# A change to a kernel

A Trainium2 kernel in Tile for eight cores. Each change is traced through the code before it is run; then its result is given, and at the end why.

## The reference

~~~python
import jax, jax.numpy as jnp
from jax import lax
import numpy as np
D_MODEL = 1024
BATCH = 1
SEQ = 128
DEPTH = 1
DEC_BATCH = 1
DEC_SEQ = 1024
PAST_LEN = 128
GRID_W = 64
CHUNK = 128
D_G = 1024
G_HEADS = 8
G_DIM = D_G // G_HEADS
D_RNN = 1024
LRU_HEADS = 16
LRU_DIM = D_RNN // LRU_HEADS
CONV_W = 4
CONV_PAD_L = 2
LRU_C = 8.0
D_FF = 4 * D_MODEL
N_MOD = 6
EPS = 1e-6
SPLITS = [D_G, 2 * D_G, 2 * D_G + D_RNN, 2 * D_G + 2 * D_RNN, 2 * D_G + 2 * D_RNN + D_MODEL]
IN_COLS = 2 * D_G + 2 * D_RNN + 2 * D_MODEL
kernel_name = "hybrid_gmlp_rglru_diffusion_step"
def _rmsnorm(x, g):
    xf = x.astype(jnp.float32)
    y = xf * lax.rsqrt(jnp.mean(xf * xf, axis=-1, keepdims=True) + EPS)
    return (y * g.astype(jnp.float32)).astype(x.dtype)
def _centred_dwconv(x, w, b):
    L = x.shape[1]
    xp = jnp.pad(x, ((0, 0), (CONV_PAD_L, CONV_W - 1 - CONV_PAD_L), (0, 0)))
    y = xp[:, 0:L] * w[0]
    for k in range(1, CONV_W):
        y = y + xp[:, k:k + L] * w[k]
    return y + b
def _lru_combine(e1, e2):
    a1, b1 = e1
    a2, b2 = e2
    return a1 * a2, a2 * b1 + b2
def _scan_dir(a, bx, h0, reverse):
    a_cum, h_zero = lax.associative_scan(_lru_combine, (a, bx), axis=1, reverse=reverse)
    return h_zero + a_cum * h0[:, None, :]
def _sgu(u, v, g_sgu, w_sp, b_sp):
    B, L, _ = v.shape
    vn = _rmsnorm(v, g_sgu).reshape(B, L // CHUNK, CHUNK, G_HEADS, G_DIM)
    s = jnp.einsum('gqp,bnpgc->bnqgc', w_sp, vn) + b_sp.T[None, None, :, :, None]
    return u * s.reshape(B, L, D_G)
def _rglru(xr, h0_f, h0_b, conv_w, conv_b, w_ra, b_ra, w_ri, b_ri, lam):
    B, L, _ = xr.shape
    xc = _centred_dwconv(xr, conv_w, conv_b)
    xh = xc.reshape(B, L, LRU_HEADS, LRU_DIM)
    r = jax.nn.sigmoid((jnp.einsum('blhi,dhij->bldhj', xh, w_ra).reshape(B, L, 2, D_RNN) + b_ra).astype(jnp.float32))
    ig = jax.nn.sigmoid((jnp.einsum('blhi,dhij->bldhj', xh, w_ri).reshape(B, L, 2, D_RNN) + b_ri).astype(jnp.float32))
    log_a = -LRU_C * r * jax.nn.softplus(-lam.astype(jnp.float32))
    a = jnp.exp(log_a)
    bx = jnp.sqrt(jnp.maximum(-jnp.expm1(2.0 * log_a), 1e-12)) * ig * xc.astype(jnp.float32)[:, :, None, :]
    h_f = _scan_dir(a[:, :, 0], bx[:, :, 0], h0_f, False)
    h_b = _scan_dir(a[:, :, 1], bx[:, :, 1], h0_b, True)
    return h_f + h_b, h_f[:, -1], h_b[:, 0]
def _layer(x, c_vec, h0_f, h0_b, p):
    mod = (jax.nn.silu(c_vec) @ p['w_ada'] + p['b_ada'])[:, None, :]
    sh1, sc1, g1, sh2, sc2, g2 = jnp.split(mod, N_MOD, axis=-1)
    h = _rmsnorm(x, p['g_pre_mix']) * (1.0 + sc1) + sh1
    z = h @ p['w_in']
    u, v, xr, gr, ga, gb = jnp.split(z, SPLITS, axis=-1)
    y_g = _sgu(jax.nn.gelu(u), jax.nn.gelu(v), p['g_sgu'], p['w_sp'], p['b_sp'])
    h_rnn, hf, hb = _rglru(xr, h0_f, h0_b, p['conv_w'], p['conv_b'], p['w_ra'], p['b_ra'],
                           p['w_ri'], p['b_ri'], p['lam'])
    y_r = h_rnn.astype(x.dtype) * jax.nn.gelu(gr)
    merged = jax.nn.sigmoid(ga) * (y_g @ p['w_br_g']) + jax.nn.sigmoid(gb) * (y_r @ p['w_br_r'])
    x = x + g1 * _rmsnorm(merged @ p['w_out'], p['g_post_mix'])
    h = _rmsnorm(x, p['g_pre_mlp']) * (1.0 + sc2) + sh2
    f = jnp.square(jax.nn.relu(h @ p['w_ff1'])) @ p['w_ff2']
    x = x + g2 * _rmsnorm(f, p['g_post_mlp'])
    return x, hf, hb
def setup_float32(seed: int = 0) -> dict:
    key = jax.random.key(0)
    ks = jax.random.split(key, 32)
    nrm = lambda k, s, sc: jax.random.normal(k, s, jnp.float32) * sc
    p_lam = jax.random.uniform(ks[20], (DEPTH, 2, D_RNN), jnp.float32, 0.9, 0.999)
    return {
        'x_prompt': nrm(ks[0], (BATCH, SEQ, D_MODEL), 1.0),
        'x_sample': nrm(ks[1], (DEC_BATCH, DEC_SEQ, D_MODEL), 1.0),
        'state_lru': nrm(ks[2], (DEC_BATCH, DEPTH, 2, D_RNN), 0.5),
        'c': nrm(ks[3], (DEC_BATCH, D_MODEL), 1.0),
        'c_ctx': nrm(ks[4], (D_MODEL,), 1.0),
        'w_ada': nrm(ks[5], (DEPTH, D_MODEL, N_MOD * D_MODEL), 0.5 * D_MODEL ** -0.5),
        'b_ada': nrm(ks[6], (DEPTH, N_MOD * D_MODEL), 0.01),
        'g_pre_mix': 1.0 + nrm(ks[7], (DEPTH, D_MODEL), 0.05),
        'g_post_mix': 1.0 + nrm(ks[8], (DEPTH, D_MODEL), 0.05),
        'g_pre_mlp': 1.0 + nrm(ks[9], (DEPTH, D_MODEL), 0.05),
        'g_post_mlp': 1.0 + nrm(ks[10], (DEPTH, D_MODEL), 0.05),
        'w_in': nrm(ks[11], (DEPTH, D_MODEL, IN_COLS), D_MODEL ** -0.5),
        'g_sgu': 1.0 + nrm(ks[12], (DEPTH, D_G), 0.05),
        'w_sp': nrm(ks[13], (DEPTH, G_HEADS, CHUNK, CHUNK), CHUNK ** -0.5),
        'b_sp': 1.0 + nrm(ks[14], (DEPTH, G_HEADS, CHUNK), 0.05),
        'conv_w': nrm(ks[15], (DEPTH, CONV_W, D_RNN), CONV_W ** -0.5),
        'conv_b': nrm(ks[16], (DEPTH, D_RNN), 0.01),
        'w_ra': nrm(ks[17], (DEPTH, 2, LRU_HEADS, LRU_DIM, LRU_DIM), LRU_DIM ** -0.5),
        'b_ra': nrm(ks[18], (DEPTH, 2, D_RNN), 0.1),
        'w_ri': nrm(ks[19], (DEPTH, 2, LRU_HEADS, LRU_DIM, LRU_DIM), LRU_DIM ** -0.5),
        'b_ri': nrm(ks[21], (DEPTH, 2, D_RNN), 0.1),
        'lam': jnp.log(p_lam) - jnp.log1p(-p_lam),
        'w_br_g': nrm(ks[22], (DEPTH, D_G, D_MODEL), D_G ** -0.5),
        'w_br_r': nrm(ks[23], (DEPTH, D_RNN, D_MODEL), D_RNN ** -0.5),
        'w_out': nrm(ks[24], (DEPTH, D_MODEL, D_MODEL), D_MODEL ** -0.5),
        'w_ff1': nrm(ks[25], (DEPTH, D_MODEL, D_FF), D_MODEL ** -0.5),
        'w_ff2': nrm(ks[26], (DEPTH, D_FF, D_MODEL), D_FF ** -0.5),
    }
def reference_float32(x_prompt, x_sample, state_lru, c, c_ctx, w_ada, b_ada, g_pre_mix, g_post_mix,
              g_pre_mlp, g_post_mlp, w_in, g_sgu, w_sp, b_sp, conv_w, conv_b, w_ra, b_ra,
              w_ri, b_ri, lam, w_br_g, w_br_r, w_out, w_ff1, w_ff2):
    y_prompt = x_prompt
    y_sample = x_sample
    B_ctx = x_prompt.shape[0]
    zeros_h = jnp.zeros((B_ctx, D_RNN), jnp.float32)
    ctx_states = []
    for l in range(DEPTH):
        p = {
            'w_ada': w_ada[l], 'b_ada': b_ada[l], 'g_pre_mix': g_pre_mix[l], 'g_post_mix': g_post_mix[l],
            'g_pre_mlp': g_pre_mlp[l], 'g_post_mlp': g_post_mlp[l], 'w_in': w_in[l], 'g_sgu': g_sgu[l],
            'w_sp': w_sp[l], 'b_sp': b_sp[l], 'conv_w': conv_w[l], 'conv_b': conv_b[l],
            'w_ra': w_ra[l], 'b_ra': b_ra[l], 'w_ri': w_ri[l], 'b_ri': b_ri[l], 'lam': lam[l],
            'w_br_g': w_br_g[l], 'w_br_r': w_br_r[l], 'w_out': w_out[l],
            'w_ff1': w_ff1[l], 'w_ff2': w_ff2[l],
        }
        y_prompt, hf, hb = _layer(y_prompt, c_ctx[None, :], zeros_h, zeros_h, p)
        ctx_states.append(jnp.stack([hf, hb], axis=1).astype(x_prompt.dtype))
        h0 = state_lru[:, l].astype(jnp.float32)
        y_sample, _, _ = _layer(y_sample, c, h0[:, 0], h0[:, 1], p)
    new_state_lru = jnp.stack(ctx_states, axis=1)
    return (y_prompt, y_sample, new_state_lru)
_drawn_inputs = setup_float32
def setup_float32(seed=0):
    import zlib
    import numpy as np
    out = dict(_drawn_inputs(seed))
    spreads = {}
    factors = {'state_lru': 7.429,
     'g_post_mix': 4.33,
     'g_pre_mlp': 3.628,
     'g_post_mlp': 4.108,
     'g_sgu': 7.947,
     'b_sp': 8.0,
     'b_ra': 2.868}
    for name, (base, spread) in spreads.items():
        noise = np.random.default_rng([zlib.crc32(name.encode()), seed]).standard_normal(out[name].shape)
        drawn = base * np.exp(spread * noise) if base else spread * noise
        out[name] = __import__('jax').numpy.asarray(drawn.astype(out[name].dtype))
    for name, factor in factors.items():
        out[name] = (out[name] * factor).astype(out[name].dtype)
    return out
def setup_inputs():
    return {k: jnp.asarray(v).astype(jnp.bfloat16) for k, v in setup_float32(0).items()}
def reference(**inputs):
    out = reference_float32(**{k: v.astype(jnp.float32) for k, v in inputs.items()})
    return jax.tree.map(lambda v: v.astype(jnp.bfloat16), out)
~~~

## The kernel

This version passes the check below. Parts that the changes do not touch are left out, as marked.

~~~python
from contextlib import ExitStack
from concourse import mybir, bass
from concourse.libnrt import PhysicalAddress, get_dma_mask_from_physical, logical_to_physical_core_id
from concourse.masks import make_identity
BF = mybir.dt.bfloat16
F32 = mybir.dt.float32
AF = mybir.ActivationFunctionType
OP = mybir.AluOpType
ET = mybir.EngineType
AX = ("core_a", "core_b", "hbm")
EPS = 1e-6
def input_shard_spec():
    return {
        "c": (None, AX),
        "c_ctx": (AX,),
        "w_ada": (None, AX, None),
        "state_lru": (None, None, None, AX),
        "g_sgu": (None, AX),
        "w_sp": (None, AX, None, None),
        "b_sp": (None, AX, None),
        "conv_w": (None, None, AX),
        "conv_b": (None, AX),
# ... lines 23 to 30 left out
def kernel(tc, ins, outs):
    nc = tc.nc
    P = 128
    NO = 144
    NH = (64, 80)
    HL = ((0, 64), (64, 144))
    FL = ((0, 88), (88, 144))
    pid = nc.partition_id()
    SYNC = mybir.DependencyInfo(mybir.DependencyClass.Sync, mybir.DependencyReason.DATA)
    xp, xsamp = ins["x_prompt"][0], ins["x_sample"][0]
    out_p, out_s, out_st = outs[0][0], outs[1][0], outs[2][0, 0]
    with ExitStack() as es:
        cst = es.enter_context(tc.sbuf_pool(name="cst", bufs=1))
        big = es.enter_context(tc.sbuf_pool(name="big", bufs=1))
        ps = es.enter_context(tc.psum_pool(name="ps", bufs=1))
        def zbank(dt=F32, name="zb"):
            return ps.tile([P, 512 if dt == F32 else 1024], dt, name=name, tag="z", bufs=6)
        def sbank(shape, dt=F32, name="sbk"):
            return ps.tile(shape, dt, name=name, tag="s", bufs=2)
        sx_all = cst.tile([P, 8, 2], F32, name="sx_all")
        ss_all = cst.tile([P, 8, 9], F32, name="ss_all")
        ag_all = cst.tile([P, 8, 2, NO], BF, name="ag_all")
        yg_all = cst.tile([P, 8, NO], BF, name="yg_all")
        yr_all = cst.tile([P, 8, NO], BF, name="yr_all")
        h2p = [cst.tile([P, 8, n], BF, name=f"h2p{i}") for i, n in enumerate(NH)]
        fr = [cst.tile([P, 8, hi - lo], BF, name=f"fr{i}") for i, (lo, hi) in enumerate(FL)]
        st_all = cst.tile([2, 8, P], BF, name="st_all")
        tok_all = cst.tile([P, 8, 1], F32, name="tok_all")
        wbr2 = [big.tile([P, 8, 1024], BF, name=f"wb{i}") for i in range(2)]
        wbg, wbr = wbr2
        mod1_all = wbr[:, :, 0:64].bitcast(F32)
        mod2_all = wbr[:, :, 64:192].bitcast(F32)
# ... lines 63 to 66 left out
        sems = list(cc.sems)
        es.enter_context(tc.manual_schedule(engines={ET.PE, ET.Activation, ET.DVE, ET.Pool, ET.SP}))
        def allgather(dst, src, sem, pat="R p f -> S p R f"):
            inc = cc.remote_dma_broadcast_einops(dst[:], src[:], remote_sem=sem, repeat=pat)
            cc.wait_inc(sem, inc, acquire=[dst[:]])
        def alltoall(dst, src, sem, pat="R p S f -> S p R f"):
            inc = cc.remote_dma_broadcast_einops(dst[:], src[:], remote_sem=sem, rearrange=pat)
            cc.wait_inc(sem, inc, acquire=[dst[:]])
        def arms():
            for arm in tc.SwitchCoreId([ET.Pool], n=128):
                me = arm.logical % 8
                def target(r):
                    pd = logical_to_physical_core_id(arm.logical - me + r, arm.node_id_4 & 1, trn_type="TRN2")
                    pa = PhysicalAddress.from_phys(pd)
                    return dict(pid=pa.pnc, routing_id=pa.rid, dma_engine_mask=get_dma_mask_from_physical(arm.pa.phys, pd))
                yield me, target
        def to_partner(dst, src, sem):
            for me, target in arms():
                cc.remote_dma(dst[:], src, remote_sem=sem, **target(me ^ 1))
            cc.wait_inc(sem, 16, acquire=[dst[:]])
        chain = []
        def bigload(out, in_, depth=3, after=None):
            d = nc.sync.dma_start(out=out, in_=in_)
            if len(chain) >= depth:
                tc.add_manual_dep(d.ins, chain[-depth].ins.name, SYNC, reason="load depth")
            if after is not None:
                tc.add_manual_dep(d.ins, after.ins.name, SYNC, reason="leave the queues to the exchange")
            chain.append(d)
        U, V, XR, GR, GA, GB = range(6)
        rvc = cst.tile([4, P], BF, name="rvc")
        rvb = cst.tile([56, P], BF, name="rvb")
        rv2 = cst.tile([11, P], BF, name="rv2")
        rv3 = cst.tile([24, P], BF, name="rv3", tag="rvb")
# ... lines 100 to 103 left out
        ada1 = [big.tile([P, 1024], BF, name=f"ada1{m}", tag=f"w{6 + m}") for m in range(2)]
# ... lines 105 to 108 left out
        xt = big.tile([P, 9, 1024], BF, name="xt", tag="xt")
        xo_row = big.tile([P, 1024], BF, name="xo_row", tag="th2")
        nc.sync.dma_start(out=xo_row[:], in_=xsamp[bass.ds(pid * 128, 128), :])
        nc.sync.dma_start(out=xt[:, 8], in_=xp)
        XS = xsamp.rearrange("(i p) d -> p i d", p=P)
        wsrc = ins["w_in"][0].rearrange("(k p) n -> p k n", p=P)
        win = [big.tile([P, 8, P], BF, name=f"win{m}", tag=f"w{m}") for m in range(6)]
        def load_w(m):
            bigload(win[m][:], wsrc[:, :, bass.ds(pid * 128 + m * 1024, 128)])
# ... lines 118 to 123 left out
        xo_rowp = big.tile([16, 1024], BF, name="xo_rowp", tag="th3")
        bigload(xo_rowp[:], xp[bass.ds(pid * 16, 16), :])
        load_w(GA)
        ada2 = big.tile([P, 4096], BF, name="ada2", tag="ada2")
# ... lines 128 to 134 left out
        def load_br(t, nm):
            src = ins[nm][0].rearrange("(k p) n -> p k n", p=P)
            for h in range(4):
                bigload(t[:, 2 * h:2 * h + 2], src[:, 2 * h:2 * h + 2])
        load_br(wbg, "w_br_g")
        wout = [big.tile([P, 1024], BF, name=f"wout{k}", tag=f"w{k}") for k in (6, 7)]
        ident = cst.tile([P, P], BF, name="ident")
        make_identity(nc, ident[:])
        ones = cst.tile([P, P], BF, name="ones")
        nc.vector.memset(ones[:], 1.0)
        mhalf = cst.tile([P, 16], F32, name="mhalf")
        nc.vector.memset(mhalf[:], -0.5)
        epst = cst.tile([P, 1], F32, name="epst")
        nc.vector.memset(epst[:], EPS)
        wblk = cst.tile([P, 4, P], BF, name="wblk")
        nc.vector.memset(wblk[:], 0.0)
        rowt = cst.tile([P, 256], BF, name="rowt")
        nc.vector.memset(rowt[:], 0.0)
        xrb = big.tile([P, 1158], BF, name="xrb", tag="xrb")
# ... lines 154 to 161 left out
        warm = cst.tile([P, 1], F32, name="warm")
        tpc = sbank([P, 4], BF, "tpc")
        nc.tensor.transpose(tpc[:], rvc[:], ident[0:4, 0:4])
        v4 = cst.tile([P, 4], F32, name="v4")
        nc.vector.tensor_copy(v4[:], tpc[:])
        thc = cst.tile([P, 2], F32, name="thc")
        nc.scalar.activation(thc[:], v4[:, 0:2], AF.Tanh, scale=0.5)
        lam = v4[:, 2:4]
        sp = cst.tile([P, 8], F32, name="sp")
        nc.vector.tensor_scalar(sp[:, 0:2], lam, -1.0, None, OP.mult)
        tch = cst.tile([P, 2], F32, name="tch")
        nc.vector.scalar_tensor_tensor(tch[:], thc[:], 1.0, v4[:, 0:2], OP.add, OP.mult)
        nc.vector.tensor_tensor(sp[:, 2:4], lam, sp[:, 0:2], OP.min)
        scT = cst.tile([P, 2], BF, name="scT")
# ... lines 176 to 180 left out
        v1 = cst.tile([P, 56], F32, name="v1")
        nc.vector.tensor_copy(v1[:], tpb[:])
        cs = cst.tile([P, 2], F32, name="cs")
        ncs = cst.tile([P, 2], F32, name="ncs")
        def modpart(w, n, dst):
            for t in range(n):
                nc.tensor.matmul(dst[:, 2 * t:2 * t + 2], lhsT=w(t), rhs=scT[:], start=True, stop=True, skip_group_check=True)
        pm1 = sbank([P, 32], name="pm1")
        modpart(lambda t: ada1[t // 8][:, 128 * (t % 8):128 * (t % 8) + 128], 16, pm1)
        m1p = cst.tile([P, 32], F32, name="m1p", tag="mp")
        nc.vector.tensor_copy(m1p[:], pm1[:])
        allgather(mod1_all, m1p, sems[0])
        ssx = cst.tile([P, 3], F32, name="ssx")
        rsx = cst.tile([P, 9], F32, name="rsx")
        junk = big.tile([P, 2, 1024], BF, name="junk", tag="L5")
# ... lines 196 to 205 left out
        wsp = cst.tile([P, P], BF, name="wsp", tag="wsp")
# ... lines 207 to 209 left out
        xo = big.tile([P, 8, NO], BF, name="xo")
# ... lines 211 to 222 left out
        v2 = cst.tile([P, 35], F32, name="v2")
# ... lines 224 to 226 left out
        hS = big.tile([P, 8, 1152], BF, name="hS", tag="hS")
        xs = [big.tile([P, 2, 1024], BF, name=f"xs{j}", tag=f"L{j}") for j in range(5)]
        def xst(i):
            return xs[i // 2][:, i % 2]
        def scale_x(i, act=False):
            if act:
                nc.scalar.activation(xst(i), xt[:, i], AF.Copy, scale=rsx[:, i:i + 1])
            else:
                nc.vector.tensor_scalar(xst(i), xt[:, i], rsx[:, i:i + 1], None, OP.mult)
        A1 = cst.tile([P, 8, 2], F32, name="A1")
        m1 = cst.tile([P, 16, 2], F32, name="m1", tag="ms")
        def evict(k, lo, hi, c, src, act):
            if act:
                nc.scalar.activation(hS[:, k, lo:hi], src, AF.Identity, scale=A1[:, k, c:c + 1], bias=m1[:, k, c:c + 1])
            else:
                nc.vector.tensor_scalar(hS[:, k, lo:hi], src, A1[:, k, c:c + 1], m1[:, k, c:c + 1], OP.mult, OP.add)
        def modsum(dst, src, o):
            nc.vector.tensor_reduce(dst.rearrange("p n c -> p (n c)"), src.rearrange("p r n -> p n r"), mybir.AxisListType.X, OP.add)
            nc.vector.tensor_tensor(dst, dst, v1[:, o:o + dst.shape[1]].unsqueeze(2).broadcast_to(list(dst.shape)), OP.add)
# ... lines 246 to 255 left out
        def tr_bank(i0, j):
            tp = zbank(BF)
            tpv = tp[:].rearrange("p (k t) -> p k t", k=2)
            for k in range(2):
                for i in range(4):
                    nc.tensor.transpose(tpv[:, k, 128 * i:128 * i + 128], xst(i0 + i)[:, 128 * (2 * j + k):128 * (2 * j + k) + 128], ident[:])
            return tpv
# ... lines 263 to 274 left out
        PIECES = ((0, 512), (512, 1024), (1024, 1152))
        def zpiece(m, lo, hi):
            zp = zbank()
            for k in range(8):
                nc.tensor.matmul(zp[:, 0:hi - lo], lhsT=win[m][:, k, :], rhs=hS[:, k, lo:hi], start=(k == 0), stop=(k == 7))
            return zp
        W = 1155
        xr_ps = {}
        def xr_mm(j):
            xr_ps[j] = zpiece(XR, *PIECES[j])
        def xr_ev(j):
            lo, hi = PIECES[j]
            off = 2 + lo if lo < 1024 else 1029
            nc.scalar.copy(xrb[:, off:off + hi - lo], xr_ps[j][:, 0:hi - lo])
        gv = big.tile([P, 9, P], BF, name="gv", tag="gv")
        gsq = big.tile([P, 9, P], BF, name="gsq", tag="gsq")
        ssv = cst.tile([P, 9], F32, name="ssv")
        v_ps = {}
        def v_mm(c0, c1):
            zp = zbank()
            for c in range(c0, c1):
                for k in range(8):
                    nc.tensor.matmul(zp[:, 128 * (c - c0):128 * (c - c0) + 128], lhsT=hS[:, k, 128 * c:128 * c + 128],
                                     rhs=win[V][:, k, :], start=(k == 0), stop=(k == 7))
            v_ps[c0] = zp
        def v_ev(c0, c1):
            nc.scalar.activation(gv[:, c0:c1], v_ps[c0][:, 0:128 * (c1 - c0)].rearrange("p (c f) -> p c f", f=P), AF.Gelu_apprx_tanh)
# ... lines 302 to 307 left out
        dg = cst.tile([P, 4, P], BF, name="dg")
        for k in range(4):
            nc.vector.tensor_scalar(dg[:, k], ident[:], convw[:, k:k + 1], None, OP.mult)
        hb = cst.tile([P, 4], F32, name="hb")
# ... lines 312 to 317 left out
        xc = big.tile([P, W], BF, name="xc", tag="xc")
        GP = ((0, 512), (512, 1024), (1024, W))
        def conv(j):
            lo, hi = GP[j]
            zp = zbank()
            for k in range(4):
                nc.tensor.matmul(zp[:, 0:hi - lo], lhsT=dg[:, k], rhs=xrb[:, lo + k:hi + k], start=(k == 0), stop=(k == 3))
            nc.vector.tensor_scalar(xc[:, lo:hi], zp[:, 0:hi - lo], convb, None, OP.add)
        th = [big.tile([P, W], F32, name=f"th{g}", tag=f"L{2 + g}") for g in range(2)]
        th += [big.tile([P, W], BF, name=f"th{g}", tag=f"th{g}") for g in (2, 3)]
        def gate(g, j):
            lo, hi = GP[j]
            gp = zbank()
            nc.tensor.matmul(gp[:, 0:hi - lo], lhsT=wblk[:, g, :], rhs=xc[:, lo:hi], start=True, stop=True)
            nc.scalar.activation(th[g][:, lo:hi], gp[:, 0:hi - lo], AF.Tanh, bias=hb[:, g:g + 1], scale=0.5)
# ... lines 333 to 354 left out
        wspT = cst.tile([P, P], BF, name="wspT")
# ... lines 356 to 358 left out
        gbc = cst.tile([P, P], BF, name="gbc", tag="wsp")
# ... lines 360 to 362 left out
        m2p = cst.tile([P, 64], F32, name="m2p", tag="mp")
# ... lines 364 to 366 left out
        vn = big.tile([P, 9, P], BF, name="vn", tag="vn")
# ... lines 368 to 372 left out
        av = [big.tile([P, W], F32, name=f"av{d}", tag=f"L{d}") for d in range(2)]
        ty = [big.tile([P, W], F32, name=f"ty{d}", tag=f"L{4 + d}") for d in range(2)]
        ag = big.tile([P, 8, 2, NO], BF, name="ag", tag="ag")
        yg = big.tile([P, 8, NO], BF, name="yg", tag="yg")
        yr = big.tile([P, 8, NO], BF, name="yr", tag="yr")
        gu = big.tile([P, 1152], BF, name="gu", tag="gu")
        ggr = big.tile([P, 1152], BF, name="ggr", tag="ggr")
        def slots(t, lo, hi):
            return t[:, lo // 128:hi // 128, 0:128] if lo < 1024 else t[:, :, 128:144]
        def pview(ap, lo):
            return ap.rearrange("p (s t) -> p s t", t=128 if lo < 1024 else 16)
        for d in range(2):
# ... lines 385 to 387 left out
        def decay(d):
            nc.vector.tensor_tensor(th[d][:], av[d][:], av[d][:], OP.mult)
            nc.vector.scalar_tensor_tensor(ty[d][:], th[d][:], 1.0, ty[d][:], OP.add, OP.mult)
        def raw_z(dst, m, idx):
            lo, hi = PIECES[idx]
            zp = zpiece(m, lo, hi)
            if dst is ag:
                nc.vector.tensor_copy(slots(ag[:, :, 0], lo, hi), pview(zp[:, 0:hi - lo], lo))
            else:
                nc.vector.tensor_copy(dst[:, lo:hi], zp[:, 0:hi - lo])
        raw_z(ag, GA, 0)
        raw_z(ag, GA, 1)
        decay(0)
        raw_z(ag, GA, 2)
        decay(1)
        tpv3 = sbank([P, 24], BF, "tpv3")
        nc.tensor.transpose(tpv3[:], rv3[:], ident[0:24, 0:24])
        nc.vector.tensor_copy(v2[:, 0:24], tpv3[:])
        rv = cst.tile([P, 9], F32, name="rv")
        nc.vector.tensor_reduce(rv[:], ss_all[:].rearrange("p r c -> p c r"), mybir.AxisListType.X, OP.add)
        nc.vector.tensor_scalar(rv[:], rv[:], 1.0 / 1024, EPS, OP.mult, OP.add)
        nc.gpsimd.tensor_tensor(rv[:], rv[:], mhalf[:, 0:9], OP.pow)
        M2 = cst.tile([P, 32, 2], F32, name="M2", tag="ms")
        modsum(M2[:], mod2_all, 16)
        load_br(wbr, "w_br_r")
        coef = cst.tile([P, 4, 8, 2], F32, name="coef")
        def vecb(o):
            return v2[:, o:o + 8].unsqueeze(2).broadcast_to([P, 8, 2])
        nc.vector.scalar_tensor_tensor(coef[:, 0], M2[:, 0:8], 0.5, vecb(0), OP.mult, OP.mult)
        nc.vector.tensor_copy(coef[:, 1], M2[:, 8:16])
        nc.vector.scalar_tensor_tensor(coef[:, 2], M2[:, 16:24], 1.0, vecb(8), OP.add, OP.mult)
        nc.vector.tensor_tensor(coef[:, 3], M2[:, 24:32], vecb(16), OP.mult)
        raw_z(gu, U, 0)
        raw_z(gu, U, 1)
        raw_z(gu, U, 2)
        for c in range(9):
            nc.vector.tensor_scalar(vn[:, c], vn[:, c], rv[:, c:c + 1], None, OP.mult)
        for d in range(2):
            nc.scalar.activation(ty[d][:], ty[d][:], AF.Sqrt, scale=0.25)
        def spatial(idx):
            lo, hi = PIECES[idx]
            c0, c1 = lo // 128, hi // 128
            n = c1 - c0
            zp = zbank()
            nc.tensor.matmul(zp[:, 0:128 * n], lhsT=ones[:], rhs=rowt[:, 0:128].unsqueeze(1).broadcast_to([P, n, P]), start=True, stop=False,
                             skip_group_check=True)
            for c in range(c0, c1):
                nc.tensor.matmul(zp[:, 128 * (c - c0):128 * (c - c0) + 128], lhsT=vn[:, c], rhs=wspT[:], start=False, stop=(c == c1 - 1),
                                 skip_group_check=True)
            return zp
        hv = [big.tile([P, W], BF, name=f"hv{d}", tag=f"L{2 + d}") for d in range(2)]
        def scan(d):
            a, b, h, h0 = av[d], ty[d], hv[d], v2[:, 33 + d:34 + d]
            if d == 0:
                nc.vector.tensor_tensor_scan(h[:, 0:1024], a[:, 0:1024], b[:, 0:1024], h0, OP.mult, OP.add)
                nc.vector.tensor_tensor_scan(h[:, 1027:W], a[:, 1027:W], b[:, 1027:W], 0.0, OP.mult, OP.add)
            else:
                nc.vector.tensor_tensor_scan(h[:, 1023::-1], a[:, 1023::-1], b[:, 1023::-1], h0, OP.mult, OP.add)
                nc.vector.tensor_tensor_scan(h[:, W - 1:1026:-1], a[:, W - 1:1026:-1], b[:, W - 1:1026:-1], 0.0, OP.mult, OP.add)
        def drive(d):
            nc.vector.scalar_tensor_tensor(ty[d][:], ty[d][:], 0.5e-6, th[2 + d][:], OP.max, OP.mult)
# ... lines 449 to 451 left out
        for idx in range(3):
            lo, hi = PIECES[idx]
            zp = zpiece(GB, lo, hi)
            nc.scalar.activation(slots(ag[:, :, 1], lo, hi), pview(zp[:, 0:hi - lo], lo), AF.Tanh, scale=0.5)
        nc.scalar.activation(ag[:, :, 0], ag[:, :, 0], AF.Tanh, scale=0.5)
        sps = [spatial(idx) for idx in range(3)]
        for idx in range(3):
            lo, hi = PIECES[idx]
# ... lines 460 to 463 left out
        for idx in range(3):
# ... lines 465 to 469 left out
        st2 = cst.tile([P, 2], BF, name="st2")
# ... lines 471 to 474 left out
        for lo, hi in ((0, 1024), (1024, 1152)):
# ... lines 476 to 478 left out
        worder = (6, 7, XR, V, GA, GB, U, GR)
        wout += [big.tile([P, 1024], BF, name=f"wout{k}", tag=f"w{k}") for k in worder[2:]]
        src = ins["w_out"][0].rearrange("(k p) n -> p k n", p=P)
        ff1 = big.tile([P, 8, 2048], BF, name="ff1")
        ff2 = [big.tile([P, 8, 1024], BF, name=f"ff2{h}", tag=("xt", "hS")[h]) for h in range(2)]
        src1 = ins["w_ff1"][0].rearrange("(k p) n -> p k n", p=P)
        src2 = ins["w_ff2"][0].rearrange("(k p) n -> p k n", p=P)
        for k in range(7):
            bigload(wout[k][:], src[:, k])
        bigload(wout[7][:], src[:, 7], after=yr_op)
# ... lines 489 to 492 left out
        cx = [big.tile([P, 8, NO], dt, name=f"cx{q}", tag=tg) for q, (dt, tg) in
              enumerate(((F32, "L4"), (F32, "L5"), (F32, "ag"), (BF, "xc")))]
        for q in (0, 2, 1, 3):
            nc.gpsimd.tensor_copy(cx[q][:, :, 0:128], coef[:, q, :, 0:1].broadcast_to([P, 8, 128]))
            nc.gpsimd.tensor_copy(cx[q][:, :, 128:144], coef[:, q, :, 1:2].broadcast_to([P, 8, 16]))
        def full(dt, name, tag):
            return big.tile([P, 8, NO], dt, name=name, tag=tag)
        TB1, TB2 = full(F32, "tb1", "L0"), full(F32, "tb2", "L1")
        X1, TT = full(F32, "x1", "L2"), full(F32, "t", "L3")
        MGT, SQ = full(BF, "mg", "gu"), full(BF, "sq", "gv")
        H2 = [big.tile([P, 8, n], BF, name=f"h2{i}", tag=("vn", "gsq")[i]) for i, n in enumerate(NH)]
        def stage(lhs, rhs, nk, n, m0, m1):
            zp = zbank()
            for m in range(m0, m1):
                for k in range(nk):
                    nc.tensor.matmul(zp[:, (m - m0) * n:(m - m0 + 1) * n], lhsT=lhs(k, m), rhs=rhs(k), start=(k == 0), stop=(k == nk - 1))
            return zp[:, 0:(m1 - m0) * n].rearrange("p (m t) -> p m t", t=n)
        def cols(w):
            return lambda k, m: w[:, k, 128 * m:128 * m + 128]
        MG = (((0, 8),), ((0, 4), (4, 8)))
        def branch(t, w, src, j, i, g):
            (lo, hi), (m0, m1) = HL[i], MG[i][g]
            zv = stage(cols(w), lambda k: src[:, k, lo:hi], 8, hi - lo, m0, m1)
            nc.vector.scalar_tensor_tensor(t[:, m0:m1, lo:hi], ag_all[:, m0:m1, j, lo:hi], 1.0, zv, OP.add, OP.mult)
        def branch_r(i, g):
            (lo, hi), (m0, m1) = HL[i], MG[i][g]
            branch(TB2, wbr, yr_all, 1, i, g)
            nc.vector.tensor_tensor(MGT[:, m0:m1, lo:hi], TB1[:, m0:m1, lo:hi], TB2[:, m0:m1, lo:hi], OP.add)
        def ssum(lo, hi):
            sps = sbank([P, hi - lo], name="ssps")
            for m in range(8):
                nc.tensor.matmul(sps[:], lhsT=ones[:], rhs=SQ[:, m, lo:hi], start=(m == 0), stop=(m == 7))
            return sps
        def rstd(sps, tag):
            n = sps.shape[1]
            r = cst.tile([P, n], F32, name=f"rst{tag}", tag="rst", bufs=2)
            nc.scalar.activation(r[:], sps[:], AF.Sqrt, scale=1.0 / 1024, bias=epst[:])
            nc.vector.reciprocal(r[:], r[:])
            return r[:].unsqueeze(1).broadcast_to([P, 8, n])
        zo = {}
        def outproj(i, g):
            (lo, hi), (m0, m1) = HL[i], MG[i][g]
            zo[i, g] = stage(lambda k, m: wout[k][:, 128 * m:128 * m + 128], lambda k: MGT[:, worder_k(k), lo:hi], 8, hi - lo, m0, m1)
            nc.scalar.activation(SQ[:, m0:m1, lo:hi], zo[i, g], AF.Square, scale=0.5)
        def out_ev(i, g):
            (lo, hi), (m0, m1) = HL[i], MG[i][g]
            nc.vector.tensor_tensor(TT[:, m0:m1, lo:hi], zo[i, g], cx[0][:, m0:m1, lo:hi], OP.mult)
        def worder_k(k):
            return k
        def mid1(i, sps):
            lo, hi = HL[i]
            r = rstd(sps, f"a{i}")
            nc.vector.tensor_tensor(TT[:, :, lo:hi], TT[:, :, lo:hi], r, OP.mult)
            nc.vector.tensor_tensor(X1[:, :, lo:hi], TT[:, :, lo:hi], xo[:, :, lo:hi], OP.add)
            nc.scalar.activation(SQ[:, :, lo:hi], X1[:, :, lo:hi], AF.Square)
            nc.vector.tensor_tensor(TT[:, :, lo:hi], X1[:, :, lo:hi], cx[2][:, :, lo:hi], OP.mult)
        def mid2(i, sps):
            lo, hi = HL[i]
            r = rstd(sps, f"b{i}")
            nc.vector.tensor_tensor(TT[:, :, lo:hi], TT[:, :, lo:hi], r, OP.mult)
            nc.vector.tensor_tensor(H2[i][:], TT[:, :, lo:hi], cx[1][:, :, lo:hi], OP.add)
            to_partner(h2p[i], H2[i][:], sems[7 + i])
        ft2 = big.tile([P, 2, 16, NO], BF, name="ft2", tag="ada2")
        fto, ftp = ft2[:, 0], ft2[:, 1]
        nrl = [0]
        def ff1_group(ft, src, i, m0, m1):
            lo, hi = HL[i]
            n = hi - lo
            zv = stage(cols(ff1), lambda k: src[:, k], 8, n, m0, m1)
            nrl[0] += 1
            rl = big.tile([P, m1 - m0, n], BF, name=f"rl{n}", tag=("rl", "xrb")[nrl[0] % 2])
            nc.scalar.activation(rl[:], zv, AF.Relu)
            nc.vector.tensor_tensor(ft[:, m0:m1, lo:hi], rl[:], rl[:], OP.mult)
# ... lines 566 to 581 left out
        tok = cst.tile([P, 1], F32, name="tok")
# ... lines 583 to 586 left out
        for m0 in (0, 8):
# ... lines 588 to 590 left out
        for m0 in (0, 8):
            ff1_group(ftp, h2p[0], 0, m0, m0 + 8)
        for m0 in range(0, 16, 4):
            ff1_group(fto, H2[1], 1, m0, m0 + 4)
        x1b = full(BF, "x1b", "yr")
        nc.gpsimd.tensor_copy(x1b[:], X1[:])
        x1row = big.tile([P, 2, 1024], BF, name="x1row", tag="L1")
        tp = zbank(BF)
        for k in range(8):
            nc.tensor.transpose(tp[0:88, 128 * k:128 * k + 128], x1b[:, k, 0:88], ident[:])
        nc.scalar.copy(x1row[0:88, 0], tp[0:88, :])
        tp = zbank(BF)
        for k in range(8):
            o = 64 * (k // 4)
            nc.tensor.transpose(tp[o:o + 64, 128 * (k % 4):128 * (k % 4) + 128], x1b[:, k, 80:144], ident[:])
# ... lines 606 to 608 left out
        strow = cst.tile([2, P], BF, name="strow")
        nc.vector.tensor_copy(strow[:], tps[:])
        allgather(st_all, strow, sems[11])
        for m0 in range(0, 16, 4):
            ff1_group(ftp, h2p[1], 1, m0, m0 + 4)
        nc.sync.dma_start(out=out_st.rearrange("s (r p) -> s r p", p=P), in_=st_all[:])
        yrow = [big.tile([88, 1024], BF, name="yrow0", tag="th2"), big.tile([128, 512], BF, name="yrow1", tag="th3")]
# ... lines 616 to 618 left out
        fs = [big.tile([P, 8, hi - lo], BF, name=f"fs{i}", tag=("yg", "vn")[i]) for i, (lo, hi) in enumerate(FL)]
        def ff2_mm(ft, j, m0, m1, extra=None):
            lo, hi = FL[j]
            n = hi - lo
            zp = zbank()
            for m in range(m0, m1):
                o = zp[:, (m - m0) * n:(m - m0 + 1) * n]
                for k in range(16):
                    nc.tensor.matmul(o, lhsT=ff2[k // 8][:, k % 8, 128 * m:128 * m + 128], rhs=ft[:, k, lo:hi],
                                     start=(k == 0), stop=(k == 15 and extra is None))
                if extra is not None:
                    nc.tensor.matmul(o, lhsT=ident[:], rhs=extra[:, m], start=False, stop=True)
            return zp[:, 0:(m1 - m0) * n].rearrange("p (m t) -> p m t", t=n)
        def partner_mm(j, m0, m1):
            nc.scalar.copy(fs[j][:, m0:m1], ff2_mm(ftp, j, m0, m1))
            if m1 == 8:
                to_partner(fr[j], fs[j][:], sems[9 + j])
        def own_mm(j, m0, m1):
            lo, hi = FL[j]
            zv = ff2_mm(fto, j, m0, m1, fr[j])
            nc.scalar.activation(SQ[:, m0:m1, lo:hi], zv, AF.Square)
            nc.vector.tensor_tensor(GB2[:, m0:m1, lo:hi], zv, cx[3][:, m0:m1, lo:hi], OP.mult)
        def own_pe(j, ps2, m0, m1):
            lo, hi = ((0, 88), (80, 144))[j]
            n = hi - lo
            sps, tp = ps2
            for o in ((0,), (0, 64))[j]:
                for m in range(m0, m1):
                    nc.tensor.matmul(sps[o:o + n, :], lhsT=SQ[:, m, lo:hi], rhs=ones[:, 0:1], start=(m == 0), stop=(m == 7),
                                     skip_group_check=True)
            for k in range(m0, m1):
                o, c = (0, k) if j == 0 else (64 * (k // 4), k % 4)
                nc.tensor.transpose(tp[o:o + n, 128 * c:128 * c + 128], GB2[:, k, lo:hi], ident[:])
        def own_rows(j, ps2):
            np_ = (88, 128)[j]
            sps, tp = ps2
            w = (1024, 512)[j]
            r = cst.tile([P, 1], F32, name=f"rr{j}")
            nc.scalar.activation(r[0:np_, :], sps[0:np_, :], AF.Sqrt, scale=1.0 / 1024, bias=epst[0:np_, :])
            nc.vector.reciprocal(r[0:np_, :], r[0:np_, :])
            nc.vector.scalar_tensor_tensor(yrow[j][:], tp[0:np_, 0:w], r[0:np_, :], x1row[0:np_, j, 0:w], OP.mult, OP.add)
            dst = ydst[j]
            for me, target in arms():
                if me:
                    cc.remote_dma(dst[:, me], yrow[j][:], remote_sem=sems[13 + j], **target(0))
                else:
                    inc = sum(target(r)["dma_engine_mask"].bit_count() for r in range(1, 8))
                    cc.wait_inc(sems[13 + j], inc, acquire=[dst])
        ydst = [wbr2[0][0:88], wbr2[1][:, :, 0:512]]
        OS = out_s.rearrange("(r t) d -> t r d", t=128)
        OPR = out_p.rearrange("(r t) d -> t r d", t=16)
        t0 = sbank([P, 1], name="ssr"), None
        partner_mm(0, 0, 4)
        partner_mm(0, 4, 8)
        own_mm(0, 0, 4)
        own_mm(0, 4, 8)
        partner_mm(1, 0, 4)
        t0 = t0[0], zbank(BF)
        own_pe(0, t0, 0, 8)
        partner_mm(1, 4, 8)
        own_rows(0, t0)
        nc.scalar.dma_start(out=OS[0:88, 0], in_=yrow[0][:])
        nc.sync.dma_start(out=OS[0:88, 1:8], in_=ydst[0][:, 1:8])
        t1 = sbank([P, 1], name="ssr1"), zbank(BF)
        own_mm(1, 0, 4)
        own_mm(1, 4, 8)
        own_pe(1, t1, 0, 4)
        own_pe(1, t1, 4, 8)
        own_rows(1, t1)
        for h in range(2):
            c = slice(512 * h, 512 * h + 512)
            (nc.scalar, nc.sync)[h].dma_start(out=OS[88:128, 1:8, c], in_=ydst[1][64 * h + 8:64 * h + 48, 1:8])
            (nc.scalar, nc.sync)[h].dma_start(out=OPR[:, 1:8, c], in_=ydst[1][64 * h + 48:64 * h + 64, 1:8])
            (nc.scalar, nc.sync)[h].dma_start(out=OS[88:128, 0, c], in_=yrow[1][64 * h + 8:64 * h + 48])
            (nc.scalar, nc.sync)[h].dma_start(out=OPR[:, 0, c], in_=yrow[1][64 * h + 48:64 * h + 64])
~~~

## The check

Each version is built for the chip and then run in the instruction-level simulator with its race detector on. The run must end, and the outputs must be finite and agree with the reference within bounds. A version can fail by a data race, a semaphore race, a deadlock, NaN or inf, wrong values, a read of memory that it has not written, or a refusal by the build. The simulator fills memory that was never written with NaN and refuses most reads of bytes that still belong to an earlier tile. Tile gives a tile its slot at its first write; tiles of one tag take their slots in the order in which the code first writes them, while other ready work may be reordered; a deadlock over slots is found when the kernel is built.

## Change 1, to the kernel above

~~~diff
--- before.py
+++ after.py
@@ -34,7 +34,7 @@
     NO = 144
     NH = (64, 80)
     HL = ((0, 64), (64, 144))
-    FL = ((0, 88), (88, 144))
+    FL = ((0, 96), (96, 144))
     pid = nc.partition_id()
     SYNC = mybir.DependencyInfo(mybir.DependencyClass.Sync, mybir.DependencyReason.DATA)
     xp, xsamp = ins["x_prompt"][0], ins["x_sample"][0]
@@ -137,7 +137,6 @@
             for h in range(4):
                 bigload(t[:, 2 * h:2 * h + 2], src[:, 2 * h:2 * h + 2])
         load_br(wbg, "w_br_g")
-        wout = [big.tile([P, 1024], BF, name=f"wout{k}", tag=f"w{k}") for k in (6, 7)]
         ident = cst.tile([P, P], BF, name="ident")
         make_identity(nc, ident[:])
         ones = cst.tile([P, P], BF, name="ones")
@@ -376,7 +375,6 @@
         yg = big.tile([P, 8, NO], BF, name="yg", tag="yg")
         yr = big.tile([P, 8, NO], BF, name="yr", tag="yr")
         gu = big.tile([P, 1152], BF, name="gu", tag="gu")
-        ggr = big.tile([P, 1152], BF, name="ggr", tag="ggr")
         def slots(t, lo, hi):
             return t[:, lo // 128:hi // 128, 0:128] if lo < 1024 else t[:, :, 128:144]
         def pview(ap, lo):
@@ -386,42 +384,50 @@
         for d in range(2):
             nc.scalar.activation(av[d][:], th[d][:], AF.Exp, bias=ncs[:, d:d + 1], scale=ncs[:, d:d + 1])
         def decay(d):
-            nc.vector.tensor_tensor(th[d][:], av[d][:], av[d][:], OP.mult)
+            (nc.vector, nc.gpsimd)[d].tensor_tensor(th[d][:], av[d][:], av[d][:], OP.mult)
             nc.vector.scalar_tensor_tensor(ty[d][:], th[d][:], 1.0, ty[d][:], OP.add, OP.mult)
-        def raw_z(dst, m, idx):
+        for idx in range(3):
             lo, hi = PIECES[idx]
-            zp = zpiece(m, lo, hi)
-            if dst is ag:
-                nc.vector.tensor_copy(slots(ag[:, :, 0], lo, hi), pview(zp[:, 0:hi - lo], lo))
-            else:
-                nc.vector.tensor_copy(dst[:, lo:hi], zp[:, 0:hi - lo])
-        raw_z(ag, GA, 0)
-        raw_z(ag, GA, 1)
-        decay(0)
-        raw_z(ag, GA, 2)
-        decay(1)
-        tpv3 = sbank([P, 24], BF, "tpv3")
-        nc.tensor.transpose(tpv3[:], rv3[:], ident[0:24, 0:24])
-        nc.vector.tensor_copy(v2[:, 0:24], tpv3[:])
+            zp = zpiece(GA, lo, hi)
+            nc.scalar.activation(slots(ag[:, :, 0], lo, hi), pview(zp[:, 0:hi - lo], lo), AF.Tanh, scale=0.5)
+        def raw_u(idx):
+            lo, hi = PIECES[idx]
+            zp = zpiece(U, lo, hi)
+            nc.vector.tensor_copy(gu[:, lo:hi], zp[:, 0:hi - lo])
         rv = cst.tile([P, 9], F32, name="rv")
         nc.vector.tensor_reduce(rv[:], ss_all[:].rearrange("p r c -> p c r"), mybir.AxisListType.X, OP.add)
         nc.vector.tensor_scalar(rv[:], rv[:], 1.0 / 1024, EPS, OP.mult, OP.add)
         nc.gpsimd.tensor_tensor(rv[:], rv[:], mhalf[:, 0:9], OP.pow)
+        decay(0)
+        tpv3 = sbank([P, 24], BF, "tpv3")
+        nc.tensor.transpose(tpv3[:], rv3[:], ident[0:24, 0:24])
+        nc.vector.tensor_scalar(v2[:, 0:8], tpv3[:, 0:8], 0.5, None, OP.mult)
+        nc.vector.tensor_copy(v2[:, 8:24], tpv3[:, 8:24])
+        nc.vector.tensor_scalar(v1[:, 32:40], v1[:, 32:40], 1.0, None, OP.add)
+        raw_u(0)
+        decay(1)
+        raw_u(1)
+        raw_u(2)
+        for c in range(9):
+            nc.vector.tensor_scalar(vn[:, c], vn[:, c], rv[:, c:c + 1], None, OP.mult)
+        M4 = big.tile([P, 4, 64], F32, name="M4", tag="ggr")
         M2 = cst.tile([P, 32, 2], F32, name="M2", tag="ms")
-        modsum(M2[:], mod2_all, 16)
+        nc.gpsimd.tensor_tensor(M4[:], mod2_all[:, 0:4], mod2_all[:, 4:8], OP.add)
+        nc.gpsimd.tensor_tensor(M4[:, 0:2], M4[:, 0:2], M4[:, 2:4], OP.add)
+        nc.gpsimd.tensor_tensor(M4[:, 0], M4[:, 0], M4[:, 1], OP.add)
+        nc.gpsimd.tensor_tensor(M2[:], M4[:, 0].rearrange("p (n c) -> p n c", c=2), v1[:, 16:48].unsqueeze(2).broadcast_to([P, 32, 2]), OP.add)
+        worder = (6, 7, XR, V, GA, GB, U, GR)
+        wout = [big.tile([P, 1024], BF, name=f"wout{k}", tag=f"w{k}") for k in worder[:4]]
+        srco = ins["w_out"][0].rearrange("(k p) n -> p k n", p=P)
+        for k in range(4):
+            bigload(wout[k][:], srco[:, k])
         load_br(wbr, "w_br_r")
-        coef = cst.tile([P, 4, 8, 2], F32, name="coef")
+        coef = cst.tile([P, 3, 8, 2], F32, name="coef")
         def vecb(o):
             return v2[:, o:o + 8].unsqueeze(2).broadcast_to([P, 8, 2])
-        nc.vector.scalar_tensor_tensor(coef[:, 0], M2[:, 0:8], 0.5, vecb(0), OP.mult, OP.mult)
-        nc.vector.tensor_copy(coef[:, 1], M2[:, 8:16])
-        nc.vector.scalar_tensor_tensor(coef[:, 2], M2[:, 16:24], 1.0, vecb(8), OP.add, OP.mult)
-        nc.vector.tensor_tensor(coef[:, 3], M2[:, 24:32], vecb(16), OP.mult)
-        raw_z(gu, U, 0)
-        raw_z(gu, U, 1)
-        raw_z(gu, U, 2)
-        for c in range(9):
-            nc.vector.tensor_scalar(vn[:, c], vn[:, c], rv[:, c:c + 1], None, OP.mult)
+        for q, o, g in ((0, 0, 0), (1, 16, 8), (2, 24, 16)):
+            nc.gpsimd.tensor_tensor(coef[:, q], M2[:, o:o + 8], vecb(g), OP.mult)
+        ggr = big.tile([P, 1152], BF, name="ggr", tag="ggr")
         for d in range(2):
             nc.scalar.activation(ty[d][:], ty[d][:], AF.Sqrt, scale=0.25)
         def spatial(idx):
@@ -453,7 +459,6 @@
             lo, hi = PIECES[idx]
             zp = zpiece(GB, lo, hi)
             nc.scalar.activation(slots(ag[:, :, 1], lo, hi), pview(zp[:, 0:hi - lo], lo), AF.Tanh, scale=0.5)
-        nc.scalar.activation(ag[:, :, 0], ag[:, :, 0], AF.Tanh, scale=0.5)
         sps = [spatial(idx) for idx in range(3)]
         for idx in range(3):
             lo, hi = PIECES[idx]
@@ -476,29 +481,28 @@
             o = lo if lo == 0 else 1027
             yr_op = nc.vector.tensor_tensor(slots(yr, lo, hi), pview(hv[0][:, o:o + hi - lo], lo), pview(ggr[:, lo:hi], lo), OP.mult)
         alltoall(yr_all, yr, sems[6])
-        worder = (6, 7, XR, V, GA, GB, U, GR)
-        wout += [big.tile([P, 1024], BF, name=f"wout{k}", tag=f"w{k}") for k in worder[2:]]
-        src = ins["w_out"][0].rearrange("(k p) n -> p k n", p=P)
+        wout += [big.tile([P, 1024], BF, name=f"wout{k}", tag=f"w{k}") for k in worder[4:]]
         ff1 = big.tile([P, 8, 2048], BF, name="ff1")
         ff2 = [big.tile([P, 8, 1024], BF, name=f"ff2{h}", tag=("xt", "hS")[h]) for h in range(2)]
         src1 = ins["w_ff1"][0].rearrange("(k p) n -> p k n", p=P)
         src2 = ins["w_ff2"][0].rearrange("(k p) n -> p k n", p=P)
-        for k in range(7):
-            bigload(wout[k][:], src[:, k])
-        bigload(wout[7][:], src[:, 7], after=yr_op)
+        for k in range(4, 7):
+            bigload(wout[k][:], srco[:, k])
+        bigload(wout[7][:], srco[:, 7], after=yr_op)
         for k in range(8):
             bigload(ff1[:, k], src1[:, k])
         for h in range(8):
             bigload(ff2[h // 4][:, 2 * (h % 4):2 * (h % 4) + 2], src2[:, 2 * h:2 * h + 2])
         cx = [big.tile([P, 8, NO], dt, name=f"cx{q}", tag=tg) for q, (dt, tg) in
-              enumerate(((F32, "L4"), (F32, "L5"), (F32, "ag"), (BF, "xc")))]
+              enumerate(((BF, "L4"), (BF, "L5"), (BF, "ag"), (BF, "xc")))]
+        csrc = (coef[:, 0], M2[:, 8:16], coef[:, 1], coef[:, 2])
         for q in (0, 2, 1, 3):
-            nc.gpsimd.tensor_copy(cx[q][:, :, 0:128], coef[:, q, :, 0:1].broadcast_to([P, 8, 128]))
-            nc.gpsimd.tensor_copy(cx[q][:, :, 128:144], coef[:, q, :, 1:2].broadcast_to([P, 8, 16]))
+            nc.gpsimd.tensor_copy(cx[q][:, :, 0:128], csrc[q][:, :, 0:1].broadcast_to([P, 8, 128]))
+            nc.gpsimd.tensor_copy(cx[q][:, :, 128:144], csrc[q][:, :, 1:2].broadcast_to([P, 8, 16]))
         def full(dt, name, tag):
             return big.tile([P, 8, NO], dt, name=name, tag=tag)
-        TB1, TB2 = full(F32, "tb1", "L0"), full(F32, "tb2", "L1")
-        X1, TT = full(F32, "x1", "L2"), full(F32, "t", "L3")
+        TB1, TB2 = full(BF, "tb1", "L0"), full(BF, "tb2", "L1")
+        X1, TT = full(BF, "x1", "L2"), full(BF, "t", "L3")
         MGT, SQ = full(BF, "mg", "gu"), full(BF, "sq", "gv")
         H2 = [big.tile([P, 8, n], BF, name=f"h2{i}", tag=("vn", "gsq")[i]) for i, n in enumerate(NH)]
         def stage(lhs, rhs, nk, n, m0, m1):
@@ -525,9 +529,11 @@
             return sps
         def rstd(sps, tag):
             n = sps.shape[1]
-            r = cst.tile([P, n], F32, name=f"rst{tag}", tag="rst", bufs=2)
-            nc.scalar.activation(r[:], sps[:], AF.Sqrt, scale=1.0 / 1024, bias=epst[:])
-            nc.vector.reciprocal(r[:], r[:])
+            sd = cst.tile([P, n], F32, name=f"sd{tag}", tag="sd")
+            r = cst.tile([P, n], BF, name=f"rst{tag}", tag="rst", bufs=2)
+            nc.scalar.activation(sd[:], sps[:], AF.Sqrt, scale=1.0 / 1024, bias=epst[:])
+            with nc.allow_low_precision("row scale, as the activations it scales"):
+                nc.vector.reciprocal(r[:], sd[:])
             return r[:].unsqueeze(1).broadcast_to([P, 8, n])
         zo = {}
         def outproj(i, g):
@@ -592,17 +598,15 @@
             ff1_group(ftp, h2p[0], 0, m0, m0 + 8)
         for m0 in range(0, 16, 4):
             ff1_group(fto, H2[1], 1, m0, m0 + 4)
-        x1b = full(BF, "x1b", "yr")
-        nc.gpsimd.tensor_copy(x1b[:], X1[:])
         x1row = big.tile([P, 2, 1024], BF, name="x1row", tag="L1")
         tp = zbank(BF)
         for k in range(8):
-            nc.tensor.transpose(tp[0:88, 128 * k:128 * k + 128], x1b[:, k, 0:88], ident[:])
-        nc.scalar.copy(x1row[0:88, 0], tp[0:88, :])
+            nc.tensor.transpose(tp[0:96, 128 * k:128 * k + 128], X1[:, k, 0:96], ident[:])
+        nc.scalar.copy(x1row[0:96, 0], tp[0:96, :])
         tp = zbank(BF)
         for k in range(8):
             o = 64 * (k // 4)
-            nc.tensor.transpose(tp[o:o + 64, 128 * (k % 4):128 * (k % 4) + 128], x1b[:, k, 80:144], ident[:])
+            nc.tensor.transpose(tp[o:o + 64, 128 * (k % 4):128 * (k % 4) + 128], X1[:, k, 80:144], ident[:])
         nc.scalar.copy(x1row[:, 1, 0:512], tp[:, 0:512])
         tps = sbank([2, P], BF, name="tps")
         nc.tensor.transpose(tps[:], st2[:], ident[:])
@@ -612,34 +616,36 @@
         for m0 in range(0, 16, 4):
             ff1_group(ftp, h2p[1], 1, m0, m0 + 4)
         nc.sync.dma_start(out=out_st.rearrange("s (r p) -> s r p", p=P), in_=st_all[:])
-        yrow = [big.tile([88, 1024], BF, name="yrow0", tag="th2"), big.tile([128, 512], BF, name="yrow1", tag="th3")]
+        yrow = [big.tile([96, 1024], BF, name="yrow0", tag="th2"), big.tile([128, 512], BF, name="yrow1", tag="th3")]
         for t in yrow:
             nc.gpsimd.tensor_copy(t[:, 0:8], tok_all[0:t.shape[0], :, 0])
         GB2 = full(BF, "gf", "gu")
         fs = [big.tile([P, 8, hi - lo], BF, name=f"fs{i}", tag=("yg", "vn")[i]) for i, (lo, hi) in enumerate(FL)]
-        def ff2_mm(ft, j, m0, m1, extra=None):
+        def ff2_mm(ft, j, m0, m1):
             lo, hi = FL[j]
             n = hi - lo
             zp = zbank()
             for m in range(m0, m1):
-                o = zp[:, (m - m0) * n:(m - m0 + 1) * n]
                 for k in range(16):
-                    nc.tensor.matmul(o, lhsT=ff2[k // 8][:, k % 8, 128 * m:128 * m + 128], rhs=ft[:, k, lo:hi],
-                                     start=(k == 0), stop=(k == 15 and extra is None))
-                if extra is not None:
-                    nc.tensor.matmul(o, lhsT=ident[:], rhs=extra[:, m], start=False, stop=True)
+                    nc.tensor.matmul(zp[:, (m - m0) * n:(m - m0 + 1) * n], lhsT=ff2[k // 8][:, k % 8, 128 * m:128 * m + 128], rhs=ft[:, k, lo:hi],
+                                     start=(k == 0), stop=(k == 15), skip_group_check=True)
             return zp[:, 0:(m1 - m0) * n].rearrange("p (m t) -> p m t", t=n)
-        def partner_mm(j, m0, m1):
+        def partner_mm(j, m0, m1, sem):
             nc.scalar.copy(fs[j][:, m0:m1], ff2_mm(ftp, j, m0, m1))
-            if m1 == 8:
-                to_partner(fr[j], fs[j][:], sems[9 + j])
+            if sem is not None:
+                s0 = 0 if j == 0 else m0
+                to_partner(fr[j][:, s0:m1], fs[j][:, s0:m1], sem)
+        own_z = {}
         def own_mm(j, m0, m1):
+            own_z[j, m0] = ff2_mm(fto, j, m0, m1)
+        def own_ev(j, m0, m1):
             lo, hi = FL[j]
-            zv = ff2_mm(fto, j, m0, m1, fr[j])
+            zv = own_z[j, m0]
+            nc.tensor.matmul(zv, lhsT=ident[:], rhs=fr[j][:, m0:m1], start=False, stop=True, skip_group_check=True)
             nc.scalar.activation(SQ[:, m0:m1, lo:hi], zv, AF.Square)
             nc.vector.tensor_tensor(GB2[:, m0:m1, lo:hi], zv, cx[3][:, m0:m1, lo:hi], OP.mult)
         def own_pe(j, ps2, m0, m1):
-            lo, hi = ((0, 88), (80, 144))[j]
+            lo, hi = (FL[0], (80, 144))[j]
             n = hi - lo
             sps, tp = ps2
             for o in ((0,), (0, 64))[j]:
@@ -650,9 +656,9 @@
                 o, c = (0, k) if j == 0 else (64 * (k // 4), k % 4)
                 nc.tensor.transpose(tp[o:o + n, 128 * c:128 * c + 128], GB2[:, k, lo:hi], ident[:])
         def own_rows(j, ps2):
-            np_ = (88, 128)[j]
             sps, tp = ps2
             w = (1024, 512)[j]
+            np_ = (96, 128)[j]
             r = cst.tile([P, 1], F32, name=f"rr{j}")
             nc.scalar.activation(r[0:np_, :], sps[0:np_, :], AF.Sqrt, scale=1.0 / 1024, bias=epst[0:np_, :])
             nc.vector.reciprocal(r[0:np_, :], r[0:np_, :])
@@ -664,30 +670,36 @@
                 else:
                     inc = sum(target(r)["dma_engine_mask"].bit_count() for r in range(1, 8))
                     cc.wait_inc(sems[13 + j], inc, acquire=[dst])
-        ydst = [wbr2[0][0:88], wbr2[1][:, :, 0:512]]
+        ydst = [wbr2[0][0:96], wbr2[1][:, :, 0:512]]
         OS = out_s.rearrange("(r t) d -> t r d", t=128)
         OPR = out_p.rearrange("(r t) d -> t r d", t=16)
         t0 = sbank([P, 1], name="ssr"), None
-        partner_mm(0, 0, 4)
-        partner_mm(0, 4, 8)
+        partner_mm(0, 0, 4, None)
+        partner_mm(0, 4, 8, sems[9])
         own_mm(0, 0, 4)
         own_mm(0, 4, 8)
-        partner_mm(1, 0, 4)
+        own_ev(0, 0, 4)
+        own_ev(0, 4, 8)
+        partner_mm(1, 0, 4, sems[10])
         t0 = t0[0], zbank(BF)
         own_pe(0, t0, 0, 8)
-        partner_mm(1, 4, 8)
         own_rows(0, t0)
-        nc.scalar.dma_start(out=OS[0:88, 0], in_=yrow[0][:])
-        nc.sync.dma_start(out=OS[0:88, 1:8], in_=ydst[0][:, 1:8])
+        nc.scalar.dma_start(out=OS[0:96, 0], in_=yrow[0][:])
+        partner_mm(1, 4, 8, sems[15])
+        nc.sync.dma_start(out=OS[0:96, 1:8], in_=ydst[0][:, 1:8])
         t1 = sbank([P, 1], name="ssr1"), zbank(BF)
         own_mm(1, 0, 4)
+        own_ev(1, 0, 4)
         own_mm(1, 4, 8)
+        own_ev(1, 4, 8)
         own_pe(1, t1, 0, 4)
         own_pe(1, t1, 4, 8)
         own_rows(1, t1)
-        for h in range(2):
-            c = slice(512 * h, 512 * h + 512)
-            (nc.scalar, nc.sync)[h].dma_start(out=OS[88:128, 1:8, c], in_=ydst[1][64 * h + 8:64 * h + 48, 1:8])
-            (nc.scalar, nc.sync)[h].dma_start(out=OPR[:, 1:8, c], in_=ydst[1][64 * h + 48:64 * h + 64, 1:8])
-            (nc.scalar, nc.sync)[h].dma_start(out=OS[88:128, 0, c], in_=yrow[1][64 * h + 8:64 * h + 48])
-            (nc.scalar, nc.sync)[h].dma_start(out=OPR[:, 0, c], in_=yrow[1][64 * h + 48:64 * h + 64])
+        for own in (True, False):
+            for h in range(2):
+                c, o = slice(512 * h, 512 * h + 512), 64 * h
+                eng = (nc.scalar, nc.sync)[h]
+                r = 0 if own else slice(1, 8)
+                src = yrow[1] if own else ydst[1][:, 1:8]
+                eng.dma_start(out=OS[96:128, r, c], in_=src[o + 16:o + 48])
+                eng.dma_start(out=OPR[:, r, c], in_=src[o + 48:o + 64])
~~~

### Trace

1. Hunks in diff order.
 - `FL` becomes (0,96),(96,144): resizes `fr`, `fs` and the ff2 column ranges.
 - `wout` for tags w6/w7 and `ggr` are declared later.
 - `decay(1)` squares on Pool. GA tanh reads PSUM directly, and the in-place `ag` tanh goes.
 - `v2[:, 0:8]` is scaled by 0.5 and `v1[:, 32:40]` gains 1.0. `M4` (tag ggr) tree-sums `mod2_all` into `M2` on Pool.
 - Four `wout` loads move before `load_br(wbr)`. `coef` shrinks to 3 rows.
 - `cx`, `TB1`, `TB2`, `X1`, `TT` become BF. `rstd` gains `sd` and a BF `r`.
 - `x1b` goes and `X1` is transposed directly, 96 rows.
 - `yrow0` and `ydst[0]` take 96 rows.
 - `ff2_mm` loses `extra`. `own_ev` adds `fr` later. `partner_mm` takes a semaphore, with sems[15] new.
 - The tail order and the final stores change.

2. Do the 96/48 shapes fit? `ff2_mm` for j=0 uses 4·96 = 384 fp32 of a 512-word bank, and j=1 uses 4·48 = 192. `fs0` is 8·96·2 = 1536 bytes in tag yg, whose first tile is 8·144·2 = 2304. `yrow0` is 2048 bytes in th2, which holds 1155·2 = 2310. The fits hold.

3. Do the output rows match? For j=1, `own_pe` uses (80,144), so row o+16 is token 96, o+48 is token 128 and o+64 is the end. `OS[96:128` takes `src[o + 16:o + 48]` and `OPR` takes `src[o + 48:o + 64]`. SQ/GB2 columns 80..95 come from `own_ev(0, ...)` and 96..143 from `own_ev(1, ...)`. For j=0, rows 0..95 go to `OS[0:96`. All tokens are covered once.

4. Is the modulation sum still right? `mod2_all` is `wbr[:, :, 64:192].bitcast(F32)`, so [P,8,64]. M4[r] = rows r + r+4 for r = 0..3, then 0+2 and 1+3, then 0+1: eight rows in all. Layout 2n+c matches `"p (n c) -> p n c"`, and the bias `v1[:, 16:48]` has 32 columns. Columns 32:40 correspond to M2 16:24, the sc2 block, so the old `OP.add` of 1.0 is preserved. The 0.5 moved to `v2[:, 0:8]`, written before `coef`. `csrc` maps q=1 to `M2[:, 8:16]`, the former copy. Operands on Pool are all SBUF. Closed in value.

5. Could `load_br(wbr)` overwrite `mod2_all` under the Pool read? `mod2_all` is a view of `wbr`, and the first M4 instruction reads it ahead of the load in the code, so Tile's access tracking orders the write after it. `M4` is 4·64·4 = 1024 bytes in ggr's 2304; its reads all precede the new place where `ggr` is declared. Closed.

6. Do the early `wout` loads hit live `win`? Tags are w6, w7, w2 (XR), w1 (V). U (w0), GA (w4), GB (w5) and GR (w3) are not among the four. The calls that consume XR and V are in left-out lines, but `ss_all` already holds the V statistics and `av` comes from XR gates, so both projections are consumed. No conflict shown.

7. Does `decay` on Pool cycle? Pool needs `av[1]` from the ACT Exp, DVE then needs `th[1]`, and ACT Sqrt needs `ty[1]`. Pool's `rv` pow precedes it and needs only earlier DVE work. Every dependency points backward in code order, so no cycle appears.

8. BF intermediates: for the row transposes `X1` was already rounded to BF through `x1b`, and reciprocal into BF is inside `nc.allow_low_precision`. A transpose of BF `X1` into a BF bank has matching dtypes. `sd` has one buffer, and its next Sqrt follows the earlier reciprocal. No fault shown.

9. Can the new tail order hang? `own_ev(0, ...)` needs the partner's `fs[0]`, sent on sems[9] before either core's wait. `own_rows(0)` precedes the last partner send, but the seven senders of rows 0 need only sems[9] and sems[10] traffic, which both partners send before waiting. sems[15] meets a separate wait; the length of `cc.sems` and any other use are in left-out lines. `fs[1][:, 0:4]` is read remotely while 4:8 is written, disjoint ranges. No cycle or race follows.

10. Does the delayed addition accumulate? In `ff2_mm`, four column groups share one bank. Each issues sixteen matmuls with `start=(k == 0)`. By the Trainium skill's PSUM page, a first-flag matmul clears the written bits over the whole 2 KiB bank on the quadrants it writes, keeping the data. By hand for `own_mm(0, 0, 4)`:
 - m=0, k=0: the bank's bits clear, columns 0:96 set; k=1..15 add there.
 - m=1, k=0: the bits clear again, columns 0:96 included; only 96:192 set.
 - m=2, k=0: only 192:288 set.
 - m=3, k=0: only 288:384 set; k=15 ends the group.
 Columns 0:288 hold correct sums with their bits clear.

11. `own_ev(0, 0, 4)` then issues `nc.tensor.matmul(zv, lhsT=ident[:], rhs=fr[j][:, m0:m1], start=False, ...)` across all 384 columns. The same page states that a matmul without the first flag overwrites where the bit is clear and adds where it is set. Columns 288:384 (m=3) become own + partner. Columns 0:288 (m=0..2) become the partner's `fr` alone, so the own half of the FF2 contraction is lost. The old code issued the `extra` matmul inside the m loop, before the next group's start. `skip_group_check=True` is now on both matmuls, so the group check that might object is off.

12. Same for the other banks: `own_mm(0, 4, 8)` loses m=4..6. For j=1 the groups are 48 wide, and columns 0:144 of 192 are overwritten. Six of eight feature blocks lose half their sum on every core and token. Is this hidden by normalisation? No: `SQ` and `GB2` both read the damaged `zv`, and the missing term is a sum over 2048 hidden units, different per element. The result scaled by `cx[3]` enters both y outputs.

13. Do not-a-number values arise? The overwriting data is `fr`, finite and fully written, acquired by the waits. Sums of squares remain positive.

14. Weighing: the tail order, the M2 tree and the early loads close. The `own_ev` accumulation fails on every schedule, since it depends only on PE program order and written bits. It should run to the end with finite outputs whose sample and prompt rows are far from the reference, so wrong values are the forecast.

Verdict before the run: it gives wrong values (chance of passing: 4 in 100).

### Result

The version gave wrong values.

~~~text
AssertionError: relative error 4.020656e-01 > 2e-2
assert 0.4020656251292805 < 0.02
~~~

## Trying a fix

Steps 10 and 11 found it. The 0.4020656 against 0.02 fits six of eight feature blocks keeping only `fr`. A repair that keeps the delayed `start=False` matmul must leave all four groups' written bits set until `own_ev`. One flag in `ff2_mm` does so for every own bank, with the delayed addition kept.

~~~diff
--- before.py
+++ after.py
@@ -629,5 +629,5 @@
                 for k in range(16):
                     nc.tensor.matmul(zp[:, (m - m0) * n:(m - m0 + 1) * n], lhsT=ff2[k // 8][:, k % 8, 128 * m:128 * m + 128], rhs=ft[:, k, lo:hi],
-                                     start=(k == 0), stop=(k == 15), skip_group_check=True)
+                                     start=(m == m0 and k == 0), stop=(k == 15), skip_group_check=True)
             return zp[:, 0:(m1 - m0) * n].rearrange("p (m t) -> p m t", t=n)
         def partner_mm(j, m0, m1, sem):
~~~

Only the first matmul of a bank now clears bits. Groups m0+1 to m0+3 find their columns clear, overwrite at k=0 and add afterwards, so `own_ev` adds `fr` over all 384 or 192 columns. Partner banks come out unchanged. Each call holds its own bank, and queue order suffices. The remaining risk is rounding: `TT`, `X1`, `cx` and `r` in BF could exceed 0.02 once the large error is gone. Chance of passing: 90 in 100.

The patched version passed the check.

The pass confirms the written bits as the fault and shows that rounding in BF stays within 0.02 for this check; the patched version was not run on a chip. The patch cures the fault and gives up neither an overlap nor any part of the change. The new flag also reaches the partner banks, which have no delayed addition and did not need it. Another place to mend is the m loop, with the identity matmul put back, but that would undo the delayed addition.

## Why change 1 failed

The rule that decides the case is the one on the Trainium skill's PSUM page. A matmul with the first flag clears the written bits of the whole bank on the quadrants it writes and keeps the data. A later matmul without the flag overwrites wherever the bit is clear. Before the change, the `extra` matmul inside the m loop ran before the next group's start, so it always met set bits. A chip would give wrong sums too: the page describes the same loss there, with no error (not run).

The trace in hindsight. The forecast of wrong values was right. Steps 10, 11 and 12 decided it, and their counts hold.

Step 9 is false where it says that the senders of rows 0 "need only sems[9] and sems[10] traffic". `sems[10]` brings `fr[1][:, 0:4]`, which only `own_ev(1, 0, 4)` reads. Rows 0 take their partner sum from `fr[0]`, on `sems[9]`. The word "only" also passes over `tok_all`: `nc.gpsimd.tensor_copy(t[:, 0:8], tok_all[0:t.shape[0], :, 0])` writes into `yrow[0]`, and the rows are written over it afterwards, so they wait for that copy. The lines that fill `tok_all` are left out.

Step 6 leaned on left-out lines for the use of XR and V, and step 9 for the length of `cc.sems`. The patched version keeps the early loads, the Pool sums and the tail order, so those doubts are settled for the check.

To carry over. When an addition is moved out of a loop over groups sharing a PSUM bank, check whether a later group's start has cleared the written bits of columns that the delayed `start=False` matmul must add to.
